# A change to a kernel

A Trainium2 kernel in raw Bass. Each change is traced through the code before it is run; then its result is given, and at the end why.

## The inputs

From the reference program:

~~~python
D_MODEL = 1024
BATCH = 1
SEQ = 256
DEPTH = 2
BLOCK = 128
EPS = 1e-6
ROPE_BASE = 10000.0
MLA_HEADS = 8
MLA_NOPE = 64
MLA_ROPE = 32
MLA_V = 64
MLA_Q_RANK = 384
MLA_KV_RANK = 256
RET_HEADS = 8
RET_DK = 64
RET_DV = 128
SWA_HEADS = 16
SWA_KV_HEADS = 2
SWA_DIM = 64
WINDOW = 128
SB_HEADS = 8
SB_DIM = 64
D_FF = 3584
N_EXPERTS = 8
TOP_K = 2
MOE_BLOCK = 256
AB_SPLITS = (MLA_Q_RANK, MLA_KV_RANK, MLA_ROPE, RET_HEADS * RET_DK, RET_HEADS * RET_DK, RET_HEADS * RET_DV, RET_HEADS * RET_DV)
AB_IN = sum(AB_SPLITS)
AB_MIX = MLA_HEADS * MLA_V + RET_HEADS * RET_DV
CD_SPLITS = (SWA_HEADS * SWA_DIM, SWA_KV_HEADS * SWA_DIM, SWA_KV_HEADS * SWA_DIM, SB_HEADS * SB_DIM, SB_HEADS * SB_DIM, SB_HEADS * SB_DIM)
CD_IN = sum(CD_SPLITS)
CD_MIX = SWA_HEADS * SWA_DIM + SB_HEADS * SB_DIM
kernel_name = "hybrid_mla_retention_swa_stickbreak_moe"
_drawn_inputs = setup_inputs
def setup_inputs(seed: int = 0) -> dict:
    key = jax.random.key(seed)
    ks = iter(jax.random.split(key, 32))
    NE = (DEPTH + 1) // 2
    NO = DEPTH // 2
    def w(shape, fan_in):
        return jax.random.normal(next(ks), shape, jnp.float32) * (fan_in ** -0.5)
    def gain(shape):
        return 1.0 + 0.02 * jax.random.normal(next(ks), shape, jnp.float32)
    return {
        'x': jax.random.normal(next(ks), (BATCH, SEQ, D_MODEL), jnp.float32),
        'ab_norm': gain((NE, D_MODEL)),
        'ab_w_in': w((NE, D_MODEL, AB_IN), D_MODEL),
        'mla_q_norm': gain((NE, MLA_Q_RANK)),
        'mla_w_uq': w((NE, MLA_Q_RANK, MLA_HEADS * (MLA_NOPE + MLA_ROPE)), MLA_Q_RANK),
        'mla_kv_norm': gain((NE, MLA_KV_RANK)),
        'mla_w_ukv': w((NE, MLA_KV_RANK, MLA_HEADS * (MLA_NOPE + MLA_V)), MLA_KV_RANK),
        'ret_gn': gain((NE, RET_HEADS * RET_DV)),
        'ab_w_out': w((NE, AB_MIX, D_MODEL), AB_MIX),
        'ffn_norm': gain((NE, D_MODEL)),
        'ffn_w_gate': w((NE, D_MODEL, D_FF), D_MODEL),
        'ffn_w_up': w((NE, D_MODEL, D_FF), D_MODEL),
        'ffn_w_down': w((NE, D_FF, D_MODEL), D_FF),
        'cd_norm': gain((NO, D_MODEL)),
        'cd_w_in': w((NO, D_MODEL, CD_IN), D_MODEL),
        'swa_sinks': 0.5 * jax.random.normal(next(ks), (NO, SWA_HEADS), jnp.float32),
        'cd_w_out': w((NO, CD_MIX, D_MODEL), CD_MIX),
        'moe_norm': gain((NO, D_MODEL)),
        'moe_router': w((NO, D_MODEL, N_EXPERTS), D_MODEL),
        'moe_w_gate': w((NO, N_EXPERTS, D_MODEL, D_FF), D_MODEL),
        'moe_w_up': w((NO, N_EXPERTS, D_MODEL, D_FF), D_MODEL),
        'moe_w_down': w((NO, N_EXPERTS, D_FF, D_MODEL), D_FF),
        'final_norm': gain((D_MODEL,)),
    }
def setup_inputs(seed=0):
    import zlib
    import numpy as np
    out = dict(_drawn_inputs(seed))
    spreads = {}
    factors = {'mla_q_norm': 8.0,
     'mla_kv_norm': 3.275,
     'ret_gn': 3.955,
     'cd_norm': 3.147,
     'swa_sinks': 26.665,
     'final_norm': 7.989,
     'ffn_norm': 3.0,
     'moe_norm': 4.513}
    for name, (base, spread) in spreads.items():
        noise = np.random.default_rng([zlib.crc32(name.encode()), seed]).standard_normal(out[name].shape)
        drawn = base * np.exp(spread * noise) if base else spread * noise
        out[name] = __import__('jax').numpy.asarray(drawn.astype(out[name].dtype))
    for name, factor in factors.items():
        out[name] = (out[name] * factor).astype(out[name].dtype)
    return out
~~~

## The kernel

This version passes the check below. Parts that the changes do not touch are left out, as marked.

~~~python
from contextlib import ExitStack
import concourse.bass as bass
from concourse import mybir
F32 = mybir.dt.float32
F32R = mybir.dt.float32r
I32 = mybir.dt.int32
U32 = mybir.dt.uint32
ALU = mybir.AluOpType
ACT = mybir.ActivationFunctionType
AX = mybir.AxisListType.X
P = 128
TB = 2
D = 1024
KD = D // P
# ... lines 15 to 17 left out
RET_H, RET_DK, RET_DV = 8, 64, 128
AB_IN = 3744
A_KV, A_KR, A_RQK, A_RV, A_RG = 384, 640, 672, 1696, 2720
MLA_H, MLA_D, NOPE = 8, 96, 64
CD_IN = 2816
SWA_H, SWA_KV, HD = 16, 2, 64
C_SK, C_SV, C_BQ, C_BK, C_BV = 1024, 1152, 1280, 1792, 2304
SB_H = 8
MIX = 1536
KM = MIX // P
FF = 3584
FC = 512
NFC = FF // FC
NE = 8
CAP = 128
PLACES = 96
PARTS = 3
AB_UNITS = 32
UNIT = 1024
NBUF = 4
SLOT = 2048
SLOT_BYTES = SLOT * 4
# ... lines 40 to 42 left out
U_CD_IN = U_FFN + 12 * NFC
CD_UNITS = 22
U_CD_OUT = U_CD_IN + CD_UNITS
U_MOE = U_CD_OUT + KM
MOE_SLOTS = 14
# ... lines 48 to 53 left out
    ident=128, g_ab=8, eps=8, incl=128, negones=128, ones=128, before=128, strict=128, iota=328, cos_m=64, sin_m=64,
    cos_r=128, sin_r=128, causal=384, dist=384, sb_neg=384, lower8=64, g_lat=5, g_mix=12,
    g_ffn=8, g_cd=8, g_one=12, g_moe=8, sinks=16, tok=2, spare=1)
CONST_AT, _at = {}, 0
for _name, _w in CONST_WIDTHS.items():
    CONST_AT[_name] = _at
# ... lines 60 to 62 left out
def trunk(nc, x, consts, decay_t, ab_w_in, w_uq, w_ukv, ab_w_out, f_gate, f_up, f_down,
          cd_w_in, cd_w_out, router, m_gate, m_up, m_down, moe_gain, final_gain, out):
    with ExitStack() as ctx:
        base = 16640
        def place(name, shape, dt=F32, at=None):
            return nc.alloc_sbuf_tensor_at(name, shape, dt, offset=base + at)[tuple(slice(None) for _ in shape)]
        H_AT, XN_AT, XT_AT, SPLIT_AT = 0, 8192, 16384, 32768
        RING_AT = SPLIT_AT + 32768
        CONST_BYTES = 4 * NCONST
        CONST_OFF = RING_AT + 7 * SLOT_BYTES
        ROW = 256
        ARENA = (base + CONST_OFF + CONST_BYTES + 1024 + ROW - 1) // ROW * ROW - base
        SMALL = ARENA - 1024
        RINGB_AT = (229344 - 7 * SLOT_BYTES) // ROW * ROW - base
        assert RINGB_AT >= ARENA + 19968, (RINGB_AT, ARENA)
        h = place("h", [P, TB, D], at=H_AT)
        xn = place("xn", [P, TB, D], at=XN_AT)
        xT_both = place("xT_both", [P, 2, KD, 256], F32R, at=XT_AT)
        xT_hi, xT_lo = xT_both[:, 0], xT_both[:, 1]
        xT32 = place("xT32", [P, KD, 256], at=XT_AT)
        xT32_at = [(k + 4) % KD for k in range(KD)]
        w_hi = place("w_hi", [P, NBUF, UNIT], F32R, at=SPLIT_AT)
        w_lo = place("w_lo", [P, NBUF, UNIT], F32R, at=SPLIT_AT + 16384)
        ring_low = place("ring_low", [P, 7 * SLOT], at=RING_AT)
        ring = [ring_low[:, s * SLOT:s * SLOT + SLOT] for s in range(7)]
# ... lines 88 to 90 left out
        def const(name, a=0, b=None):
            o = CONST_AT[name]
            return cst[:, o + a:o + (CONST_WIDTHS[name] if b is None else b)]
# ... lines 94 to 145 left out
        xe_hi = place("xe_hi", [P, KD, CAP], F32R, at=XT_AT)
        xe_lo = place("xe_lo", [P, KD, CAP], F32R, at=XT_AT + 8192)
        eh = [place(f"eh{i}", [PLACES, FC], at=ARENA + 2048 * i) for i in range(2)]
        hT_hi = [place(f"hT_hi{i}", [P, 4, P], F32R, at=(ARENA + 4096, XT_AT + 4096)[i]) for i in range(2)]
        hT_lo = [place(f"hT_lo{i}", [P, 4, P], F32R, at=(ARENA + 6144, XT_AT + 6144)[i]) for i in range(2)]
        squares = place("squares", [P, D], at=XT_AT)
        g_moe_row = place("g_moe_row", [P, D], at=XT_AT + 12288)
        y_hi = place("y_hi", [PLACES, D], F32R, at=ARENA + 8192)
# ... lines 154 to 160 stand in the diff
        row_to = place("row_to", [PLACES, 1], U32, at=ARENA + 13504)
        gate_next = place("gate_next", [P, 1], at=ARENA + 13536)
        place_gate = place("place_gate", [PLACES, 1], at=ARENA + 13568)
        spare_row = place("spare_row", [P, 1], at=ARENA + 13600)
        h_rows = nc.dram_tensor("h_rows", (256 + CAP, D), F32).ap()
        xn_rows = nc.dram_tensor("xn_rows", (256, D), F32).ap()
        pickT = place("pickT", [PLACES, TB, P], F32R, at=ARENA + 14336)
        rt = place("rt", [P, 1024], at=ARENA + 15360)
# ... lines 169 to 174 stand in the diff
        snk, rsm = small[:, 116:148], small[:, 148:180]
        pb = [ctx.enter_context(nc.psum_tensor(f"bank{i}", [P, 512], F32))[:, :] for i in range(8)]
        def sem(name):
            return ctx.enter_context(nc.semaphore(name))
        slot_full = [sem(f"slot_full{s}") for s in range(MOE_SLOTS)]
        hi_ready, split_ready, unit_used = (sem(n) for n in ("hi_ready", "split_ready", "unit_used"))
        dve_step, act_step = sem("dve_step"), sem("act_step")
        tables_in = sem("tables_in")
        consts_in, decay_in, router_in, gain_in, g_moe_in, rows_scaled, out_done = (
            sem(n) for n in ("consts_in", "decay_in", "router_in", "gain_in", "g_moe_in", "rows_scaled",
                             "out_done"))
        y_left, zero_set = sem("y_left"), sem("zero_set")
        sq_done, rms_done, rstd_done, xn_done, xT_banked, xT_hi_done, xT_done, h_done = (
            sem(n) for n in ("sq_done", "rms_done", "rstd_done", "xn_done", "xT_banked", "xT_hi_done",
                             "xT_done", "h_done"))
        ab_evac = sem("ab_evac")
        fill_set = sem("fill_set")
        x_in = [sem(f"x_in{half}") for half in range(2)]
# ... lines 193 to 200 left out
        s_banked, nm_done, exp_done, pT_banked, pT_done, pv_done = (
            sem(n) for n in ("s_banked", "nm_done", "exp_done", "pT_banked", "pT_done", "pv_done"))
        mla_out = sem("mla_out")
        ret_banked, ret_decayed, ret_out, gn_var, gn_sd, gn_out = (
            sem(n) for n in ("ret_banked", "ret_decayed", "ret_out", "gn_var", "gn_sd", "gn_out"))
        f_silu, f_prod, f_hi_done, f_lo_done, f_gsum, f_usum, f_gpart, f_upart = (
            sem(n) for n in ("f_silu", "f_prod", "f_hi_done", "f_lo_done", "f_gsum", "f_usum", "f_gpart",
                             "f_upart"))
        f_left = sem("f_left")
        out0_half, f_diag_done, f_row_banked, f_row_done, f_gated = (
            sem(n) for n in ("out0_half", "f_diag_done", "f_row_banked", "f_row_done", "f_gated"))
        out1_upper = sem("out1_upper")
        cd_evac, cT_banked, cT_act, cT_dve, p_done = (
            sem(n) for n in ("cd_evac", "cT_banked", "cT_act", "cT_dve", "p_done"))
        z_banked, ln_done, sp_done, acc_banked, t_done, a_done, sb_pv = (
            sem(n) for n in ("z_banked", "ln_done", "sp_done", "acc_banked", "t_done", "a_done",
                             "sb_pv"))
        logits_banked, shifted, exp_logits, sel_done, pos_banked, count_done = (
            sem(n) for n in ("logits_banked", "shifted", "exp_logits", "sel_done", "pos_banked", "count_done",))
# ... lines 220 to 225 stand in the diff
            sc_banked, sc_done = (
                sem("e_" + n) for n in ("gather_banked", "gather_hi", "gathered", "pgt_banked", "silu", "prod",
                                        "h_banked", "hT", "hT_lo", "y", "sc_banked", "sc_done"))
        posm = rt[:, 0:16].rearrange("p (e t) -> p e t", t=TB)
        class Steps:
            def __init__(self, sem, eng=None):
                self.sem, self.n, self.eng = sem, 0, eng
            def __call__(self, ins):
                self.n += 1
                ins.then_inc(self.sem, 1)
            def settle(self):
                self.eng.wait_ge(self.sem, self.n)
        vs, as_ = Steps(dve_step), Steps(act_step)
        def f32(ap):
            return ap.bitcast(F32)
        def bc(ap, n, at=1):
            shape = list(ap.shape)
            shape.insert(at, n)
            return ap.unsqueeze(at).to_broadcast(shape)
        def mm3(out_, a_hi, a_lo, b_hi, b_lo, first, last, **kw):
            nc.tensor.matmul(out_, a_hi, b_hi, start=first, stop=False, **kw)
            nc.tensor.matmul(out_, a_hi, b_lo, start=False, stop=False, **kw)
            return nc.tensor.matmul(out_, a_lo, b_hi, start=False, stop=last, **kw)
# ... lines 249 to 256 left out
        def sums_of_squares(act, use, by_block):
            for tb in range(TB):
                if use:
                    act.wait_ge(h_done, 4 * use - (2 * (1 - tb) if by_block else 0))
                nc.scalar.activation(xn[:, tb, :], h[:, tb, :], ACT.Square,
                                     accum_out=ss[:, tb:tb + 1]).then_inc(sq_done, 1)
            act.wait_ge(sq_done, 2 * use + 2)
            nc.scalar.activation(rms, ss, ACT.Sqrt, bias=const("eps", 0, 1), scale=1.0 / D).then_inc(rms_done, 1)
        def inverse_rms(dve, use):
            dve.wait_ge(rms_done, use + 1)
            nc.vector.reciprocal(rstd, rms).then_inc(rstd_done, 1)
        def turned_act(act, use, gain, dst, ks=range(KD)):
            for k in ks:
                act.wait_ge(xT_banked, 4 * use + k // 2 + 1)
                nc.scalar.activation(dst[:, k, :], norm_bank(use, k), ACT.Copy,
                                     scale=const(gain, k, k + 1)).then_inc(xT_hi_done, 1)
        def turned_dve(dve, use, gain, ks=range(KD)):
# ... lines 274 to 278 left out
        def norm_bank(use, k):
            return pb[{2: (2, 3, 4, 6), 3: (6, 7, 2, 3)}.get(use, (4, 5, 6, 7))[k // 2]][:, (k % 2) * 256:(k % 2) * 256 + 256]
        def norm_pe(pe, use, ks=range(KD)):
# ... lines 282 to 805 left out
        def cd_load(sp, j):
# ... lines 807 to 810 left out
            src = cd_w_in[0].rearrange("(k p) n -> p k n", p=P)[:, ks, col:col + width]
            sp.dma_start(ring[s][:, :].rearrange("p (k n) -> p k n", n=width), src).then_inc(slot_full[s], 16)
        def out1_load(sp, i):
            s = OUT1_SLOTS[i][0]
            n, h = OUT1_LOADS[i]
            src = cd_w_out[0, 512 * h:512 * h + 512, 512 * n:512 * n + 512].rearrange("(k p) n -> p k n", p=P)
# ... lines 817 to 840 left out
        def pt_bank(i):
            return pb[5 if i == SWA_H - 1 else 6][:, 0:384]
        def mixT1_lo(k):
# ... lines 844 to 849 stand in the diff
                for tb in range(TB):
                    bank, scale = pb[2 * (c % 2) + tb], rstd[:, tb:tb + 1]
                    if c == 0:
                        nc.scalar.activation(kdup[:, tb, :].rearrange("p (g r d) -> p g r d", g=2, r=2),
                                             bc(bank[:, 0:P].rearrange("p (g d) -> p g d", d=HD), 2, 2),
                                             ACT.Copy, scale=scale)
                        ins = nc.scalar.activation(sv1[:, tb, :], bank[:, P:256], ACT.Copy, scale=scale)
                    else:
                        dst = (None, sq1[:, tb, 0:512], sq1[:, tb, 512:1024], bqk1[:, tb, 0:512],
# ... lines 859 to 861 left out
            def cT_out(r, scale):
                act.wait_ge(cT_banked, r + 1)
                b = T_BLOCKS[r]
                nc.scalar.activation(cT[:, b:b + 2, :].rearrange("p b t -> p (b t)"), pb[T_BANKS[r]], ACT.Copy,
                                     scale=scale).then_inc(cT_act, 1)
            def exponentials(i):
# ... lines 868 to 870 left out
                for t, (a, b) in enumerate(((0, 129), (129, 386))):
                    nc.scalar.activation(p_sb1[i % 2][:, a:b], s_sb1[i % 2][:, a:b], ACT.Exp, scale=-1.0,
                                         bias=nm[:, 2 * i + t:2 * i + t + 1],
                                         accum_out=sm[:, 2 * i + t:2 * i + t + 1]).then_inc(exp_done, 1)
# ... lines 875 to 901 left out
            for d in range(L1_UNITS):
# ... lines 903 to 925 left out
                if d == 0:
                    sums_of_squares(act, 2, False)
                    nc.scalar.preload_act_table_set("natural_log_exp_and_others")
                    act.wait_ge(rstd_done, 3)
# ... lines 930 to 936 left out
                if d == 13:
                    cT_out(4, 0.125)
                if d == 17:
# ... lines 940 to 945 stand in the diff
                nc.vector.tensor_scalar(xT32[:, xT32_at[k], :], norm_bank(3, k), const("g_moe", k, k + 1), None,
                                        ALU.mult).then_inc(xT_hi_done, 1)
        def l1_dve(dve):
# ... lines 949 to 988 left out
                    nc.vector.tensor_tensor(v, v, bc(const("before"), 2), ALU.mult).then_inc(sp_done, 1)
# ... lines 990 to 995 left out
            for d in range(L1_UNITS):
# ... lines 997 to 1026 left out
                    normalised(swa_at(d, 1))
                if d == 12:
                    cT_out(3)
                if d == 16:
# ... lines 1031 to 1036 stand in the diff
                for tb in range(TB):
                    if (n, tb) == (1, 0):
                        dve.wait_ge(out1_upper, 1)
                    if (n, tb) == (1, 1):
                        x32_dve(dve, range(4))
                        dve.wait_ge(unit_used, U_CD_OUT + KM + NBUF)
                    nc.vector.tensor_tensor(h[:, tb, w], h[:, tb, w], pb[OUT1_BANKS[n][tb]], ALU.add).then_inc(h_done, 1)
        def l1_pe(pe):
            def project(d):
                pe.wait_ge(split_ready, U_CD_IN + d + 1)
# ... lines 1047 to 1049 left out
                buf = (U_CD_IN + d) % NBUF
# ... lines 1051 to 1068 left out
            def output(d):
                n, kp = OUT1_ORDER[d - CD_UNITS]
                buf = (U_CD_IN + d) % NBUF
# ... lines 1072 to 1079 left out
                for i in range(4):
                    kk, tb = (i % 2, i // 2) if ends else (i // 2, i % 2)
# ... lines 1082 to 1227 left out
        def f_hi(act, kind, c, first, units=range(4)):
# ... lines 1229 to 1238 left out
        def f_lo(dve, kind, first, units=range(4)):
# ... lines 1240 to 1281 left out
        def f_down_pe(pe, first, start, stop, fT_hi=fT_hi, fT_lo=fT_lo):
# ... lines 1283 to 1369 left out
                nc.vector.tensor_scalar(f_diag[:, tb, :], const("ident"), rstd[:, tb:tb + 1], None,
                                        ALU.mult).then_inc(f_diag_done, 1)
# ... lines 1372 to 1378 left out
            nc.tensor.matmul(pb[7][:, 0:256], const("ones"), f_diag.rearrange("p b t -> p (b t)"), start=True,
                             stop=True).then_inc(f_row_banked, 1)
# ... lines 1381 to 1447 left out
        M_BEFORE = [loaded[s] for s in range(MOE_SLOTS)]
        def m_loaded(m, q):
            s = m_slot[m]
            return slot_full[s], 16 * (3 * q + (M_BEFORE[s] + m // MOE_SLOTS + 1))
# ... lines 1452 to 1480 left out
        def moe_sp(sp, part):
            n, q0 = len(plan), NE * part
# ... lines 1483 to 1490 left out
        def m_src(m, u):
            return ring[m_slot[m]][:, u * UNIT:u * UNIT + UNIT]
        def m_units(item):
            n0 = 4 * items.index(item)
            return [(n // 2, n % 2, n, (U_MOE + n) % NBUF) for n in range(n0, n0 + 4)]
        def m_hi(act, item, q, units=slice(0, 4)):
            for m, u, n, buf in m_units(item)[units]:
                hi_unit(act, m_src(m, u), buf, UNIT, m_loaded(m, q), UPE * q + (U_MOE + n))
        def m_lo(dve, item, q, units=slice(0, 4)):
            for m, u, n, buf in m_units(item)[units]:
                lo_unit(dve, m_src(m, u), buf, UNIT, UPE * q + (U_MOE + n))
        LAST = NFC - 1
        def gather_act(act, r, q):
            act.wait_ge(gather_banked, 2 * q + (r + 1))
            nc.scalar.activation(xe_hi[:, 4 * r:4 * r + 4, :].rearrange("p k t -> p (k t)"), pb[2 + r],
                                 ACT.Copy).then_inc(gather_hi, 1)
        def gather_dve(dve, r, q):
            dve.wait_ge(gather_hi, 2 * q + (r + 1))
            nc.vector.tensor_tensor(xe_lo[:, 4 * r:4 * r + 4, :].rearrange("p k t -> p (k t)"), pb[2 + r],
                                    f32(xe_hi[:, 4 * r:4 * r + 4, :].rearrange("p k t -> p (k t)")),
                                    ALU.subtract).then_inc(gathered, 1)
        def gather_pe(pe, r):
            for kk in range(4):
                k = 4 * r + kk
                for tb in range(TB):
                    ins = nc.tensor.matmul(pb[2 + r][:, kk * P:kk * P + P], xn[:, tb, k * P:k * P + P],
                                           pick[:, tb, :], start=tb == 0, stop=tb == 1)
            ins.then_inc(gather_banked, 1)
        def turn_rows(pe, r):
            for kk in range(4):
                k = 4 * r + kk
                ins = nc.tensor.transpose(pb[2 + r][:, kk * P:kk * P + P], xe_rows[:, k * P:k * P + P],
                                          const("ident"))
            ins.then_inc(gather_banked, 1)
        def one(e):
# ... lines 1526 to 1532 stand in the diff
            for tb in range(TB):
                ins = nc.tensor.matmul(pb[7][:, 0:NE + 1], pick[:, tb, :], tok_gate[:, tb, :], start=tb == 0,
                                       stop=tb == 1)
            ins.then_inc(rows_banked, 1)
        def rows_dve(dve, e, q, part):
            dve.wait_ge(rows_banked, q + 1)
            found = pb[7][:, 0:1]
            nc.vector.tensor_scalar(spare_row, found, 0.0, const("spare"), ALU.is_equal, ALU.mult).then_inc(spare_done, 1)
# ... lines 1541 to 1543 left out
            nc.vector.scalar_tensor_tensor(out=row_next, in0=found, scalar=-1.0, in1=spare_row, op0=ALU.add,
                                           op1=ALU.add).then_inc(rows_done, 1)
        def moe_gp(gp, part):
            q0 = NE * part
            if part:
                gp.wait_ge(sc_done, 4 * part + 4)
# ... lines 1550 to 1572 left out
        def moe_act(act, part):
# ... lines 1574 to 1577 left out
            def turned(c, q):
# ... lines 1579 to 1585 left out
            def spare_zero():
                for t in hT_hi + hT_lo:
                    nc.scalar.activation(t[:, :, PLACES:P], const("ident").rearrange("p (j t) -> p j t", j=4), ACT.Copy,
                                         scale=0.0).then_inc(zero_set, 1)
            def outputs(q, last):
                act.wait_ge(row_ready, q + 1)
                for n in range(2):
# ... lines 1593 to 1596 left out
                    dst = y_hi if last else y_rows
                    nc.scalar.activation(dst[:, n * 512:n * 512 + 512], pb[4 + n][0:PLACES], ACT.Copy,
                                         scale=place_gate).then_inc(y_scaled, 1)
            def expert(e, q, last):
# ... lines 1601 to 1616 left out
                m_hi(act, ("g", 0), q + 1, slice(3, 4))
                m_hi(act, ("u", 0), q + 1)
                silu_(0, q + 1)
# ... lines 1620 to 1628 stand in the diff
            with act.Fori(0, NE - 1) as e:
                expert(e, e + q0, False)
            most = fullest(act, part)
            expert(NE - 1, q0 + NE - 1, True)
            if part:
                act.wait_ge(sc_done, 4 * part + 8)
            return most
        def moe_dve(dve, part):
            def product(c, q):
                dve.wait_ge(*m_used("u", c, q))
                dve.wait_ge(e_silu, 7 * q + (c + 1))
                nc.vector.tensor_tensor(eh[c % 2], eh[c % 2], pb[2 * (c % 2) + 1][0:PLACES], ALU.mult).then_inc(e_prod, 1)
            def rest(c, q):
                dve.wait_ge(hT_done, 7 * q + (c + 1))
                nc.vector.tensor_tensor(hT_lo[c % 2][:, :, 0:PLACES],
                                        pb[6][:, 0:4 * PLACES].rearrange("p (j t) -> p j t", j=4),
                                        f32(hT_hi[c % 2][:, :, 0:PLACES]), ALU.subtract).then_inc(hT_lo_done, 1)
# ... lines 1646 to 1652 left out
            def add():
# ... lines 1654 to 1658 left out
            def expert(e, q, last):
# ... lines 1660 to 1692 left out
                for r in range(2):
                    gather_dve(dve, r, q + 1)
                m_lo(dve, ("g", 0), q + 1)
                m_lo(dve, ("u", 0), q + 1)
            q0 = NE * part
# ... lines 1698 to 1708 stand in the diff
            most = fullest(dve, part)
            expert(NE - 1, q0 + NE - 1, True)
            dve.wait_ge(sc_done, 4 * part + 8)
            return most
        def moe_pe(pe, part):
            def gate_up(kind, c, q, units=slice(0, 4)):
                bank = pb[2 * (c % 2) + (kind == "u")]
                for m, u, n, buf in m_units((kind, c))[units]:
                    pe.wait_ge(split_ready, UPE * q + (U_MOE + n + 1))
# ... lines 1718 to 1722 left out
                    ins.then_inc(unit_used, 1)
# ... lines 1724 to 1744 left out
            def down_last(q):
                pe.wait_ge(hT_lo_done, 7 * q + (LAST + 1))
                units = m_units(("d", LAST))
                for t, nn in ((0, 0), (0, 1), (1, 0), (1, 1), (2, 0), (3, 0), (2, 1), (3, 1)):
                    m, u, n, buf = units[t]
# ... lines 1750 to 1776 left out
                            ins = nc.tensor.transpose(pb[7][0:PLACES, tb * P:tb * P + P], pick[:, tb, 0:PLACES], const("ident"))
# ... lines 1778 to 1797 left out
            def first(q):
                pe.wait_ge(gathered, 2 * q + 1)
                pe.wait_ge(e_prod, 7 * q + 1)
                gate_up("g", 0, q, slice(0, 2))
# ... lines 1802 to 1815 stand in the diff
            with pe.Fori(0, NE - 1) as e:
                expert(e + q0, False)
# ... lines 1818 to 1834 stand in the diff
                for k in range(4, KD):
                    ins = nc.tensor.transpose(norm_bank(3, k)[:, tb * P:tb * P + P], h[:, tb, k * P:k * P + P],
                                              const("ident"))
                    if tb and k % 2:
                        ins.then_inc(xT_banked, 1)
            pe.wait_ge(router_in, 16)
            turn_right(0)
# ... lines 1842 to 1895 stand in the diff
                                              in0=pb[5][:, 0:16].rearrange("p (t e) -> p t e", t=TB), scalar=1.0,
# ... lines 1897 to 1902 stand in the diff
            nc.vector.tensor_copy(cnt_i[:, 0:1], cmax).then_inc(count_done, 1)
            for tb in range(TB):
                vs(nc.vector.tensor_scalar(shf[:, tb * NE:tb * NE + NE], l3[:, tb, :], lmax[:, tb:tb + 1],
# ... lines 1906 to 1912 stand in the diff
            vs.settle()
            vs(nc.vector.tensor_reduce(den, num.rearrange("p (t e) -> p t e", e=NE), AX, ALU.add))
            vs.settle()
# ... lines 1916 to 1926 left out
        def last_root(act, part):
            nc.scalar.preload_act_table(ACT.Sqrt)
            for tb in range(TB):
# ... lines 1930 to 1932 left out
                nc.scalar.activation(rms[:, tb:tb + 1], ss[:, tb:tb + 1], ACT.Sqrt, bias=const("eps", 0, 1),
                                     scale=1.0 / D).then_inc(rms_done, 1)
# ... lines 1935 to 1944 left out
        def _(sp):
# ... lines 1946 to 2013 left out
            sp.wait_ge(split_ready, U_CD_OUT)
            m_load(sp, m_slot.index(2), 0)
            sp.wait_ge(unit_used, U_CD_OUT + NBUF)
            sp.dma_start(g_moe_row, moe_gain).then_inc(g_moe_in, 16)
            sp.wait_ge(split_ready, U_CD_OUT + 2)
            m_load(sp, m_slot.index(3), 0)
            sp.wait_ge(pv_done, MLA_H + SWA_H)
            m_load(sp, m_slot.index(9), 0)
            for s, last in ((4, 5), (5, 6), (6, 8)):
                sp.wait_ge(split_ready, U_CD_OUT + last)
                m_load(sp, m_slot.index(s), 0)
            sp.wait_ge(sb_pv, SB_H)
            for s in (10, 11, 12):
                m_load(sp, m_slot.index(s), 0)
# ... lines 2028 to 2033 stand in the diff
                sp.wait_ge(xn_done, tb + 1)
                sp.dma_start(out[0, tb * P:tb * P + P, :], xn[:, tb, :]).then_inc(out_done, 16)
            sp.wait_ge(out_done, 32)
# ... lines 2037 to 2042 stand in the diff
                turned_act(act, 0, "g_ab", xT_hi, range(2 * d, 2 * d + 2))
                l0_hi(act, d)
            turned_act(act, 0, "g_ab", xT_hi, range(6, KD))
# ... lines 2046 to 2069 left out
        def _(gp):
            overflow(gp, moe_gp, moe_gp(gp, 0))
        @block.tensor
# ... lines 2073 to 2078 stand in the diff
            norm_pe(pe, 0)
            l0_pe(pe)
            ffn_pe(pe)
# ... lines 2082 to 2085 left out
        def _(dve):
            vs.eng = dve
            nc.vector.memset(fill, 1.0).then_inc(fill_set, 1)
# ... lines 2089 to 2094 stand in the diff
            dve.wait_ge(consts_in, 16)
            for d in range(3):
                turned_dve(dve, 0, "g_ab", range(2 * d, 2 * d + 2))
# ... lines 2098 to 2148 left out
    lg = np.log1p(-(2.0 ** (-5.0 - np.arange(RET_H))))
# ... lines 2150 to 2182 left out
~~~

## The check

Each version is built for the chip and then run in the instruction-level simulator with its race detector on. The run must end, and the outputs must be finite and agree with the reference within bounds. A version can fail by a data race, a semaphore race, a deadlock, NaN or inf, wrong values, a read of memory that it has not written, or a refusal by the build. The simulator fills memory that was never written with NaN and refuses most reads of bytes that still belong to an earlier tile. The race detector takes semaphore waits and drains, with what follows from them, as order. Queue order serves between TensorE's matmuls and transposes, except in the row-tile case below; on another engine it does not order a compute instruction's write after an earlier compute instruction's read, whatever the distance. It also counts as data races, when nothing orders them, two engines on one PSUM bank and 32-partition quadrant, reads included; two matmuls from different row tiles of one tiling mode into one bank and quadrant; and two Pool instructions in which different Q7 cores both read or both write the same 16 partitions, the cores being counted from each operand's start partition. A wait on an engine's compute instruction covers its earlier compute instructions. Most reads of SBUF or PSUM bytes last written under another tensor's name are refused, padding included.

## Change 1, to the kernel above

~~~diff
--- before.py
+++ after.py
@@ -154,7 +154,8 @@
         y_rows = place("y_rows", [PLACES, D], at=ARENA + 8192)
         xe_rows = place("xe_rows", [P, D], at=XT_AT + 12288)
         y_lo = place("y_lo", [PLACES, D], F32R, at=XT_AT + 12288)
-        pick = place("pick", [P, TB, CAP], at=ARENA + 12288)
+        pick_r = place("pick_r", [P, TB, CAP], F32R, at=ARENA + 12288)
+        pick = pick_r.bitcast(F32)
         tok_gate = place("tok_gate", [P, TB, NE + 1], at=ARENA + 13312)
         row_from = place("row_from", [P, 1], U32, at=ARENA + 13440)
         row_next = place("row_next", [P, 1], U32, at=ARENA + 13472)
@@ -169,6 +170,17 @@
         cnt_i = place("cnt_i", [P, 2], I32, at=ARENA + 19456)
         fgain = place("fgain", [P, D], at=CONST_OFF + 4 * CONST_AT["causal"])
         router_sb = place("router_sb", [P, KD, NE], at=SMALL + 768)
+        PRE_HI_AT = (CONST_OFF + 4 * (CONST_AT["cos_m"] + 40), ARENA, ARENA + 4096, XN_AT)
+        pre_hi = [place(f"pre_hi{n}", [P, UNIT], F32R, at=at) for n, at in enumerate(PRE_HI_AT)]
+        pre_lo = [place(f"pre_lo{n}", [P, UNIT], F32R, at=RINGB_AT + 4096 * n) for n in range(4)]
+        h_hi = place("h_hi", [P, TB, D], F32R, at=SPLIT_AT)
+        h_lo = place("h_lo", [P, TB, D], F32R, at=SPLIT_AT + 16384)
+        unread = place("unread", [P, D], at=SPLIT_AT + 8192)
+        first_rows = place("first_rows", [P, D], at=XT_AT + 4096)
+        place_rstd = place("place_rstd", [P, 1], at=ARENA + 13632)
+        sel_r = place("sel_r", [P, 16], F32R, at=ARENA + 15360 + 4 * 336)
+        strict_r = place("strict_r", [P, P], F32R, at=ARENA + 15360 + 4 * 512)
+        ones_r = place("ones_r", [P, P], F32R, at=ARENA + 15360 + 4 * 640)
         ss, rms, rstd = small[:, 0:2], small[:, 2:4], small[:, 4:6]
         ss4, rs4, ri4 = small[:, 8:12], small[:, 12:16], small[:, 16:20]
         mx, nm, sm = small[:, 20:52], small[:, 52:84], small[:, 84:116]
@@ -220,6 +232,11 @@
         pick_done, y_scaled, pickT_done = (sem(n) for n in ("pick_done", "y_scaled", "pickT_done"))
         rows_banked, spare_done, rows_done, row_ready, gates_done = (
             sem(n) for n in ("rows_banked", "spare_done", "rows_done", "row_ready", "gates_done"))
+        early_hi_done, early_lo_done, h_hi_done, h_lo_done, x32_act, exact_set, rstd_banked, rstd_set = (
+            sem(n) for n in ("early_hi_done", "early_lo_done", "h_hi_done", "h_lo_done", "x32_act", "exact_set",
+                             "rstd_banked", "rstd_set"))
+        first_banked, first_scaled, first_turned, first_hi, first_lo = (
+            sem("first_" + n) for n in ("banked", "scaled", "turned", "hi", "lo"))
         h_out, xn_out, rows_in, added, row_free, h_back = (
             sem(n) for n in ("h_out", "xn_out", "rows_in", "added", "row_free", "h_back"))
         gather_banked, gather_hi, gathered, pgt_banked, e_silu, e_prod, h_banked, hT_done, hT_lo_done, y_done, \
@@ -844,6 +861,8 @@
             return mixT1_lo_swa[:, k, :] if k < 8 else mixT1_lo_sb[:, k - 8, :]
         def mixT1_bank(k):
             return pb[SWA_BANK if k < 8 else SB_BANK][:, 0:256]
+        def pre_src(n):
+            return ring[7 + n // 2][:, (n % 2) * UNIT:(n % 2) * UNIT + UNIT]
         def l1_act(act):
             def evac(c):
                 act.wait_ge(unit_used, U_CD_IN + CHUNK_END[c] + NBUF)
@@ -940,6 +959,10 @@
                     cT_out(6, 0.125)
                 if d == 20:
                     cT_out(8, 1.0)
+                if d == 27:
+                    act.wait_ge(nm_done, MLA_H + SWA_H)
+                    act.wait_ge(slot_full[7], 16)
+                    nc.scalar.activation(pre_hi[0], pre_src(0), ACT.Copy).then_inc(early_hi_done, 1)
         def x32_dve(dve, ks):
             for k in ks:
                 dve.wait_ge(xT_banked, 12 + k // 2 + 1)
@@ -1031,6 +1054,13 @@
                     cT_out(5)
                 if d == 20:
                     cT_out(7)
+                if d == 27:
+                    dve.wait_ge(early_hi_done, 1)
+                    nc.vector.tensor_tensor(pre_lo[0], pre_src(0), f32(pre_hi[0]), ALU.subtract).then_inc(early_lo_done, 1)
+            for n in range(1, 4):
+                dve.wait_ge(hi_ready, U_MOE + n + 1)
+                nc.vector.tensor_tensor(pre_lo[n], pre_src(n), f32(pre_hi[n]), ALU.subtract).then_inc(
+                    split_ready, 2 if n == 1 else 1)
             dve.wait_ge(unit_used, U_CD_OUT + KM - 1 + NBUF)
             for n in range(2):
                 w = slice(n * 512, n * 512 + 512)
@@ -1526,7 +1556,7 @@
             return slice(e, e + 1) if isinstance(e, int) else bass.ds(e, 1)
         def prepare_pick(dve, e, part):
             for tb in range(TB):
-                nc.vector.tensor_scalar(pick[:, tb, :], const("iota", PLACES * part + 1, PLACES * part + CAP + 1),
+                nc.vector.tensor_scalar(pick_r[:, tb, :], const("iota", PLACES * part + 1, PLACES * part + CAP + 1),
                                         posm[:, one(e), tb], None, ALU.is_equal).then_inc(pick_done, 1)
         def rows_pe(pe, q):
             pe.wait_ge(pick_done, 2 * q + 2)
@@ -1620,9 +1650,9 @@
             q0 = NE * part
             if part:
                 m_hi(act, ("g", 0), q0)
-            for r in range(2):
-                gather_act(act, r, q0)
-            m_hi(act, ("u", 0), q0)
+                for r in range(2):
+                    gather_act(act, r, q0)
+            m_hi(act, ("u", 0), q0, slice(0 if part else 2, 4))
             silu_(0, q0)
             if not part:
                 spare_zero()
@@ -1698,11 +1728,16 @@
             if part:
                 prepare_pick(dve, 0, part)
                 m_lo(dve, ("g", 0), q0)
-            for r in range(2):
-                gather_dve(dve, r, q0)
-            if not part:
+                for r in range(2):
+                    gather_dve(dve, r, q0)
+                m_lo(dve, ("u", 0), q0)
+            else:
                 gates(dve)
-            m_lo(dve, ("u", 0), q0)
+                m_lo(dve, ("u", 0), 0, slice(2, 3))
+                dve.wait_ge(unit_used, U_MOE + 4 + NBUF)
+                rows_scale(dve, 0)
+                m_lo(dve, ("u", 0), 0, slice(3, 4))
+                rows_scale(dve, 1)
             rows_dve(dve, 0, q0, part)
             with dve.Fori(0, NE - 1) as e:
                 expert(e, e + q0, False)
@@ -1802,14 +1837,16 @@
                 pe.wait_ge(gathered, 2 * q + 2)
                 gate_up("g", 0, q, slice(2, 4))
             q0 = NE * part
-            pe.wait_ge(rows_scaled, TB)
-            pe.wait_ge(pick_done, 2 * q0 + 2)
-            pe.wait_ge(sc_done, 4 * part + 4)
             if part:
+                pe.wait_ge(rows_scaled, TB)
+                pe.wait_ge(pick_done, 2 * q0 + 2)
+                pe.wait_ge(sc_done, 4 * part + 4)
                 pe.wait_ge(y_done, 2 * part)
-            for r in range(2):
-                gather_pe(pe, r)
-            first(q0)
+                for r in range(2):
+                    gather_pe(pe, r)
+                first(q0)
+            else:
+                first_pe(pe)
             pe.wait_ge(gates_done, 1)
             rows_pe(pe, q0)
             gate_up("u", 0, q0)
@@ -1818,17 +1855,22 @@
             most = fullest(pe, part)
             expert(q0 + NE - 1, True)
             return most
-        lg, gt, eq, rank, sel = (rt[:, a:b] for a, b in ((36, 52), (64, 192), (192, 320), (320, 336), (336, 352)))
+        lg, gt, eq, gt_eq, rank = (rt[:, a:b] for a, b in ((36, 52), (64, 192), (192, 320), (64, 320), (320, 336)))
+        sel = sel_r.bitcast(F32)
         lmax, shf, ex, num, den, rden, cmax, pos1 = (
             rt[:, a:b] for a, b in ((352, 354), (356, 372), (372, 388), (388, 404), (404, 406), (406, 408),
                                     (408, 409), (412, 428)))
         def route_pe(pe):
             def logits(ks):
                 for k in ks:
-                    pe.wait_ge(xT_hi_done, 3 * KD + k + 1)
+                    if k < 6:
+                        pe.wait_ge(xT_hi_done, 3 * KD + k + 1)
+                    else:
+                        pe.wait_ge(x32_act, k - 5)
                     for tb in range(TB):
-                        ins = nc.tensor.matmul(pb[tb][:, 0:NE], xT32[:, xT32_at[k], tb * P:tb * P + P],
-                                               router_sb[:, k, :], start=k == 0, stop=k == KD - 1)
+                        ins = nc.tensor.matmul(pb[4][:, tb * NE:tb * NE + NE], xT32[:, xT32_at[k], tb * P:tb * P + P],
+                                               router_sb[:, k, :], start=(k, tb) == (0, 0), stop=k == KD - 1,
+                                               skip_group_check=True)
                 return ins
             def turn_right(tb):
                 pe.wait_ge(h_done, 11 + tb)
@@ -1842,54 +1884,121 @@
             logits(range(2))
             turn_right(1)
             logits(range(2, KD)).then_inc(logits_banked, 1)
+            pe.wait_ge(exact_set, 2)
             pe.wait_ge(sel_done, 1)
-            s0, s1 = sel[:, 0:NE], sel[:, NE:2 * NE]
-            nc.tensor.matmul(pb[5][:, 0:16], const("strict"), sel, start=True, stop=False, skip_group_check=True)
-            nc.tensor.matmul(pb[5][:, 8:16], const("ones"), s0, start=False, stop=False, skip_group_check=True)
-            nc.tensor.matmul(pb[5][:, 16:24], const("ones"), s0, start=False, stop=False, skip_group_check=True)
-            nc.tensor.matmul(pb[5][:, 16:24], const("ones"), s1, start=False, stop=True,
+            nc.tensor.matmul(pb[5][:, 0:16], strict_r, sel_r, start=True, stop=False, skip_group_check=True)
+            for a in (8, 16):
+                nc.tensor.matmul(pb[5][:, a:a + 8], ones_r, sel_r[:, 0:NE], start=False, stop=False,
+                                 skip_group_check=True)
+            nc.tensor.matmul(pb[5][:, 16:24], ones_r, sel_r[:, NE:2 * NE], start=False, stop=True,
                              skip_group_check=True).then_inc(pos_banked, 1)
+        def first_pe(pe):
+            pe.wait_ge(pick_done, 2)
+            pe.wait_ge(rstd_done, 4)
+            for tb in range(TB):
+                ins = nc.tensor.matmul(pb[0][:, 0:1], pick[:, tb, :], rstd[:, tb:tb + 1], start=tb == 0, stop=tb == 1)
+            ins.then_inc(rstd_banked, 1)
+            for r in range(2):
+                w = slice(512 * r, 512 * r + 512)
+                for tb in range(TB):
+                    pe.wait_ge(h_lo_done, 2 * tb + r + 1)
+                    nc.tensor.matmul(pb[6 + r], pick_r[:, tb, :], h_hi[:, tb, w], start=tb == 0, stop=False)
+                    ins = nc.tensor.matmul(pb[6 + r], pick_r[:, tb, :], h_lo[:, tb, w], start=False, stop=tb == 1)
+                ins.then_inc(first_banked, 1)
+            for k in range(KD):
+                if k % 4 == 0:
+                    pe.wait_ge(first_scaled, k // 4 + 1)
+                ins = nc.tensor.transpose(pb[2 + k // 4][:, (k % 4) * P:(k % 4) * P + P],
+                                          first_rows[:, k * P:k * P + P], const("ident"))
+                if k % 2:
+                    ins.then_inc(first_turned, 1)
+            for n in range(4):
+                pe.wait_ge(first_lo, n + 1)
+                pe.wait_ge(early_lo_done, 1)
+                pe.wait_ge(split_ready, U_MOE + n + 1)
+                for kk in range(2):
+                    k, w = 2 * n + kk, slice(kk * 512, kk * 512 + 512)
+                    ins = mm3(pb[0], xe_hi[:, k, :], xe_lo[:, k, :], pre_hi[n][:, w], pre_lo[n][:, w], k == 0,
+                              k == KD - 1)
+                ins.then_inc(unit_used, 1)
+        def early_up(n):
+            m, u, _, buf = m_units(("u", 0))[n]
+            return m, m_src(m, u), buf
         def route_act(act):
+            for n in range(1, 4):
+                act.wait_ge(unit_used, U_CD_OUT + 8 + NBUF)
+                act.wait_ge(slot_full[7 + n // 2], 16 * (M_BEFORE[7 + n // 2] + 1))
+                nc.scalar.activation(pre_hi[n], pre_src(n), ACT.Copy).then_inc(hi_ready, 2 if n == 1 else 1)
             nc.scalar.preload_act_table(ACT.Sqrt)
-            for tb in range(TB):
+            act.wait_ge(z_banked, SB_H)
+            for dst, name in ((strict_r, "strict"), (ones_r, "ones")):
+                nc.scalar.activation(dst, const(name), ACT.Copy).then_inc(exact_set, 1)
+            def square_sums(tb):
+                act.wait_ge(unit_used, U_CD_OUT + 9 + NBUF)
                 act.wait_ge(h_done, 11 + tb)
-                nc.scalar.activation(xn[:, tb, :], h[:, tb, :], ACT.Square,
-                                     accum_out=ss[:, tb:tb + 1]).then_inc(sq_done, 1)
+                act.wait_ge(sq_done, 6 + tb)
+                nc.scalar.activation(unread, h[:, tb, :], ACT.Square, accum_out=ss[:, tb:tb + 1]).then_inc(sq_done, 1)
+            def rounded(tb, w):
+                act.wait_ge(unit_used, U_CD_OUT + 11 + tb + NBUF)
+                nc.scalar.activation(h_hi[:, tb, w], h[:, tb, w], ACT.Copy).then_inc(h_hi_done, 1)
+            square_sums(0)
+            rounded(0, slice(0, D))
+            rounded(1, slice(0, 512))
+            act.wait_ge(h_done, 12)
+            rounded(1, slice(512, D))
+            for k in (6, 7):
+                act.wait_ge(xT_banked, 12 + k // 2 + 1)
+                nc.scalar.activation(xT32[:, xT32_at[k], :], norm_bank(3, k), ACT.Copy,
+                                     scale=const("g_moe", k, k + 1)).then_inc(x32_act, 1)
+            square_sums(1)
             act.wait_ge(sq_done, 8)
             nc.scalar.activation(rms, ss, ACT.Sqrt, bias=const("eps", 0, 1), scale=1.0 / D).then_inc(rms_done, 1)
-            m_hi(act, ("g", 0), 0)
+            for n in range(2):
+                m, src, buf = early_up(n)
+                act.wait_ge(*m_loaded(m, 0))
+                act.wait_ge(unit_used, U_CD_OUT + 9 + n + NBUF)
+                nc.scalar.activation(w_hi[:, buf, :], src, ACT.Copy).then_inc(hi_ready, 1)
+            nc.scalar.preload_act_table(ACT.Exp)
+            for j in range(4):
+                act.wait_ge(first_turned, j + 1)
+                nc.scalar.activation(xe_hi[:, 2 * j:2 * j + 2, :].rearrange("p k t -> p (k t)"),
+                                     pb[2 + j // 2][:, (j % 2) * 256:(j % 2) * 256 + 256], ACT.Copy).then_inc(first_hi, 1)
             act.wait_ge(shifted, 1)
             nc.scalar.activation(ex, shf, ACT.Exp).then_inc(exp_logits, 1)
+        def rows_scale(dve, tb):
+            nc.vector.scalar_tensor_tensor(out=xn[:, tb, :], in0=h[:, tb, :], scalar=rstd[:, tb:tb + 1],
+                                           in1=g_moe_row, op0=ALU.mult, op1=ALU.mult).then_inc(rows_scaled, 1)
+        def early_lo(dve, n):
+            _, src, buf = early_up(n)
+            dve.wait_ge(hi_ready, U_MOE + 4 + n + 1)
+            nc.vector.tensor_tensor(w_lo[:, buf, :], src, f32(w_hi[:, buf, :]), ALU.subtract).then_inc(split_ready, 1)
         def route_dve(dve):
-            x32_dve(dve, range(4, KD))
-            inverse_rms(dve, 3)
-            dve.wait_ge(rstd_done, 4)
-            dve.wait_ge(g_moe_in, 16)
-            def rows_scale(tb):
-                nc.vector.scalar_tensor_tensor(out=xn[:, tb, :], in0=h[:, tb, :], scalar=rstd[:, tb:tb + 1],
-                                               in1=g_moe_row, op0=ALU.mult, op1=ALU.mult).then_inc(rows_scaled, 1)
-            rows_scale(0)
+            def rest(tb, r):
+                w = slice(512 * r, 512 * r + 512)
+                dve.wait_ge(h_hi_done, 1 if tb == 0 else 2 + r)
+                nc.vector.tensor_tensor(h_lo[:, tb, w], h[:, tb, w], f32(h_hi[:, tb, w]),
+                                        ALU.subtract).then_inc(h_lo_done, 1)
+            rest(0, 0)
+            x32_dve(dve, range(4, 6))
+            rest(0, 1)
+            rest(1, 0)
             dve.wait_ge(logits_banked, 1)
-            for tb in range(TB):
-                vs(nc.vector.tensor_copy(lg[:, tb * NE:tb * NE + NE], pb[tb][:, 0:NE]))
+            vs(nc.vector.tensor_copy(lg, pb[4][:, 0:16]))
             vs.settle()
             l3 = lg.rearrange("p (t i) -> p t i", i=NE)
-            for tb in range(TB):
-                l = l3[:, tb, :]
-                g3 = gt[:, 64 * tb:64 * tb + 64].rearrange("p (j i) -> p j i", i=NE)
-                e3 = eq[:, 64 * tb:64 * tb + 64].rearrange("p (j i) -> p j i", i=NE)
-                vs(nc.vector.tensor_tensor(g3, bc(l, NE, 1), bc(l, NE, 2), ALU.is_gt))
-                vs(nc.vector.tensor_tensor(e3, bc(l, NE, 1), bc(l, NE, 2), ALU.is_equal))
+            for o, op in ((gt, ALU.is_gt), (eq, ALU.is_equal)):
+                vs(nc.vector.tensor_tensor(o.rearrange("p (t j i) -> p t j i", t=TB, i=NE), bc(l3, NE, 2), bc(l3, NE, 3),
+                                           op))
             vs.settle()
             vs(nc.vector.tensor_tensor(eq.rearrange("p (t n) -> p t n", t=TB), eq.rearrange("p (t n) -> p t n", t=TB),
                                        bc(const("lower8"), TB, 1), ALU.mult))
             vs.settle()
-            vs(nc.vector.tensor_tensor(gt, gt, eq, ALU.add))
+            vs(nc.vector.tensor_reduce(rank, gt_eq.rearrange("p (q j i) -> p j q i", q=2, i=NE),
+                                       mybir.AxisListType.XY, ALU.add))
             vs.settle()
-            vs(nc.vector.tensor_reduce(rank, gt.rearrange("p (j i) -> p j i", i=NE), AX, ALU.add))
-            vs.settle()
-            nc.vector.tensor_scalar(sel, rank, 2.0, None, ALU.is_lt).then_inc(sel_done, 1)
-            rows_scale(1)
+            nc.vector.tensor_scalar(sel_r, rank, 2.0, None, ALU.is_lt).then_inc(sel_done, 1)
+            inverse_rms(dve, 3)
+            rest(1, 1)
             dve.wait_ge(sel_done, 1)
             dve.wait_ge(pos_banked, 1)
             vs(nc.vector.scalar_tensor_tensor(out=posm.rearrange("p e t -> p t e"),
@@ -1897,6 +2006,22 @@
                                               in1=sel.rearrange("p (t e) -> p t e", t=TB), op0=ALU.add, op1=ALU.mult))
             vs.settle()
             prepare_pick(dve, 0, 0)
+            early_lo(dve, 0)
+            dve.wait_ge(rstd_banked, 1)
+            nc.vector.tensor_copy(place_rstd, pb[0][:, 0:1]).then_inc(rstd_set, 1)
+            dve.wait_ge(g_moe_in, 16)
+            dve.wait_ge(rstd_set, 1)
+            for r in range(2):
+                w = slice(512 * r, 512 * r + 512)
+                dve.wait_ge(first_banked, r + 1)
+                nc.vector.scalar_tensor_tensor(out=first_rows[:, w], in0=pb[6 + r], scalar=place_rstd,
+                                               in1=g_moe_row[:, w], op0=ALU.mult, op1=ALU.mult).then_inc(first_scaled, 1)
+            for j in range(4):
+                dve.wait_ge(first_hi, j + 1)
+                hi_ = xe_hi[:, 2 * j:2 * j + 2, :].rearrange("p k t -> p (k t)")
+                nc.vector.tensor_tensor(xe_lo[:, 2 * j:2 * j + 2, :].rearrange("p k t -> p (k t)"),
+                                        pb[2 + j // 2][:, (j % 2) * 256:(j % 2) * 256 + 256], f32(hi_),
+                                        ALU.subtract).then_inc(first_lo, 1)
             vs(nc.vector.tensor_reduce(cmax, pb[5][:, 16:24], AX, ALU.max))
             vs(nc.vector.tensor_reduce(lmax, l3, AX, ALU.max))
             vs.settle()
@@ -1906,7 +2031,7 @@
                                            rstd[:, tb:tb + 1], ALU.subtract, ALU.mult))
             vs.settle()
             dve.sem_inc(shifted, 1)
-            m_lo(dve, ("g", 0), 0)
+            early_lo(dve, 1)
         def gates(dve):
             dve.wait_ge(exp_logits, 1)
             vs(nc.vector.tensor_tensor(num, ex, sel, ALU.mult))
@@ -2028,6 +2153,7 @@
             for s, last in ((0, 11), (1, 12)):
                 sp.wait_ge(split_ready, U_CD_OUT + last)
                 m_load(sp, m_slot.index(s), 0)
+            sp.wait_ge(unit_used, U_MOE + 4 + NBUF)
             sp.dma_start(fgain, final_gain).then_inc(gain_in, 16)
             overflow(sp, moe_sp, moe_sp(sp, 0))
             for tb in range(TB):
@@ -2037,6 +2163,7 @@
         @block.scalar
         def _(act):
             as_.eng = act
+            act.sem_inc(gather_hi, 2)
             nc.scalar.preload_act_table(ACT.Sqrt)
             act.wait_ge(consts_in, 16)
             for d in range(3):
@@ -2073,6 +2200,7 @@
         def _(pe):
             pe.sem_inc(unit_used, NBUF)
             pe.sem_inc(h_banked, 1)
+            pe.sem_inc(gather_banked, 2)
             pe.wait_ge(fill_set, 1)
             for n in (512, 512, P):
                 nc.tensor.matmul(pb[0][:, 0:n], fill[:, 0:P], fill[:, 0:n], start=True, stop=True)
@@ -2089,6 +2217,7 @@
             dve.sem_inc(f_lo_done, 2)
             dve.sem_inc(f_prod, 2)
             dve.sem_inc(e_prod, 1)
+            dve.sem_inc(gathered, 2)
             dve.sem_inc(sc_done, 4)
             dve.sem_inc(y_scaled, 2)
             dve.sem_inc(row_free, 1)
~~~

### Trace

1. The diff in order.
   - `pick_r` is added, with `pick` as its bitcast.
   - New tiles: `pre_hi`/`pre_lo`, `h_hi`/`h_lo` over the split buffers, `unread`, `first_rows`, `place_rstd`, and exact matrices in `rt`.
   - New semaphores: `early_*`, `h_*_done`, `x32_act`, `exact_set`, `rstd_*`, `first_*`.
   - `pre_src(n)` reads ring slots 7 and 8.
   - Units 0 to 3 of ("g",0) are split early, and `hi_ready`/`split_ready` rise by 2 at n=1.
   - `moe_act`, `moe_dve` and `moe_pe` skip the first gather when `part` is 0.
   - Logits move to bank 4, and the rank becomes one XY reduction.
   - `first_pe` uses banks 0, 2, 3, 6 and 7. `route_act` and `route_dve` feed it.
   - SP waits on `unit_used` before `fgain`. Three semaphores get an initial 2.

2. Do the split counts still agree? U_MOE = U_CD_OUT + 12. ACT raises `hi_ready` to U_MOE+2, +3, +4 for n=1, 2, 3. DVE waits for U_MOE+2, +3, +4 and raises `split_ready` the same way. Unit 0 has `early_hi_done` and `early_lo_done`, and PE waits for the latter. `early_up` then gives +5 and +6, and `m_hi(..., slice(2, 4))` gives +7 and +8. On DVE, `early_lo(0)`, `early_lo(1)`, slice(2,3) and slice(3,4) match. The counts close.

3. Can ring slots 7 and 8 be refilled while PE still needs `pre_lo`? `pre_lo[n]` lies at RINGB_AT+4096n, seemingly on top of its own source. The placement of the upper ring is left out. A subtract onto identical addresses is elementwise. A refill keyed on `split_ready` would come too soon, but the added `sp.wait_ge(unit_used, U_MOE + 4 + NBUF)` stands before `moe_sp`. All four units have been read by then. The same wait protects `pre_hi[0]` from `fgain`. Closed.

4. Do `h_hi`, `h_lo` and `unread` overlap live split buffers? If U_FFN is 44, as 32+12 suggests (its line is left out), U_CD_OUT is 150 and U_MOE is 162, each 2 mod 4. `unread` is hi buffer 2, last used by output unit 8; its wait is U_CD_OUT+9+NBUF. `h_hi[:, 0]` is buffer 0, used by unit 10, with wait +11. `h_hi[:, 1]` is buffer 1, used by unit 11, with wait +12. `early_up` takes buffers 2 and 3 after `sq_done` 8 and waits +9 and +10. Remaining up units 2 and 3 take buffers 0 and 1 only after first-gate units have been used, hence after PE read `h_hi`. Closed.

5. Does `rows_scale(0)` overwrite `pre_hi[3]` at XN_AT? DVE first waits `unit_used` U_MOE+4+NBUF, so PE's n=3 is complete. `g_moe_row` is read before `rows_done`. The gather into `xe_rows` is in left-out lines; rows cannot be named before `rows_done`.

6. Logits in bank 4: the start at (k,tb)=(0,0) clears the bits of the bank. The tb=1 group's first product has start false and overwrites its clear columns. The Trainium skill's PSUM page describes that single-first idiom for disjoint columns. k=0..5 use `xT_hi_done` 25..30, and k=6, 7 use `x32_act` 1, 2. `sq_done` reaches 8 and `rms_done` reaches 4. Values close. `sel` is written through `sel_r`, so the bitcast has written bytes.

7. `first_pe`, start. Bank 0 takes the rstd gather, and DVE copies it to `place_rstd`. PE's later gate start in bank 0 waits `first_lo` 1, which follows that copy on DVE. Banks 6 and 7 are filled one at a time, with `first_banked` raised after each; DVE reads bank 6 at 1 and bank 7 at 2. PE transposes go to banks 2 and 3, so no conflict arises there. `first_rows` at XT_AT+4096 covers xT32 slots 4..7, whose reads end before `logits_banked`. Closed.

8. `first_pe`, transposes. `pb[2 + k // 4][:, (k % 4) * P:...]` puts k=0, 1 in bank 2 columns 0..255, k=2, 3 in bank 2 columns 256..511, and k=4..7 in bank 3. The only wait is under `if k % 4 == 0`. The signal is `if k % 2: ins.then_inc(first_turned, 1)`. Thus k=1 raises `first_turned` to 1 and PE goes to k=2 and k=3 with no wait.
   ACT at j=0 does `act.wait_ge(first_turned, j + 1)`, met at 1, and reads `pb[2 + j // 2][:, (j % 2) * 256:...]`, which is bank 2 columns 0..255. Is there an edge from that read to PE's k=2 transpose, or from k=3 to the read? PE does not wait on `first_hi` before k=2, and ACT needs only 1. Neither edge exists. All 128 partitions are used, so all quadrants are shared.

9. Do disjoint columns excuse this? The Trainium skill's PSUM page says that collisions go by bank and 32-partition quadrant, whatever columns are touched. The check says the same, reads included. They do not.

10. The same place with DVE. At j=0 DVE waits `first_hi` 1 and reads bank 2 columns 0..255. ACT at j=1 waits `first_turned` 2 and reads bank 2 columns 256..511. ACT has no wait on `first_lo`, so two engines read bank 2 unordered. Bank 3 repeats it at j=2 and j=3: ACT is released at 3 while k=6 and k=7 may still be written. The former `gather_act` waited for a whole bank, and each bank had one ACT read before DVE's.

11. Can the run stop earlier? DVE reaches the `first_hi` waits after `first_scaled`, PE needs only `first_scaled` for its transposes, and ACT's earlier steps do not depend on them. No cycle shows. Layer-1 tenants of ARENA and XN_AT under `pre_hi[1..3]` are in left-out lines, so nothing rests on them. Operand types of the new matmuls pair F32R with F32R and F32 with F32.

12. Forecast. Values, counts and space appear sound, so the build and the arithmetic should get through. The fault expected first is the unordered access to PSUM bank 2: ACT's half-bank copy against PE's k=2, 3 transposes, followed by ACT against DVE on the same bank. No semaphore closes either, so a detector based on waits should report it.

Verdict before the run: it fails with a data race (chance of passing: 7 in 100).

### Result

The version failed with a data race.

~~~text
PsumBankConflict: PSUM bank conflict (core 0): Activation READ(bank2) and the earlier PE WRITE(bank2) both use PSUM bank 2, partitions 0-31, and nothing orders them: the earlier instruction is PE instruction #2688 and engine Activation is only synchronized with PE instructions through #2686.
Prior Instruction I-8182 :  PE Matmult out=[dt.float32@bank2_set+384:[[512, 128], [1, 128]]] in=[dt.float32@cst_63_set:[[2784, 128], [1, 128]], dt.float32@first_rows_161_set+384:[[1024, 128], [1, 128]]] start_tensor_calc=True stop_tensor_calc=True is_transpose=True tile_size=(128, 128) tile_position=(0, 0)  update:S[first_turned]++1
Current Instruction I-2510 : ACT Activation wait:S[first_turned]>=1 out=[dt.float32r@xe_hi_123_set:[[1024, 128], [1, 256]]] in=[dt.float32@bank2_set:[[512, 128], [1, 256]], 0, 1, 0] func=ActivationFunctionType.Copy  update:S[first_hi]++1
~~~

## Trying a fix

Step 8 found this: PE #2688 is the k=3 transpose (bank2+384), unordered with ACT's j=0 read, released at `first_turned` 1 (#2686). Step 10's ACT-DVE overlap needs curing too. Each half-bank wait must cover its whole bank: counts 2, 2, 4, 4, needing no left-out bank's tenancy.

~~~diff
--- before.py
+++ after.py
@@ -1961,5 +1961,5 @@
             nc.scalar.preload_act_table(ACT.Exp)
             for j in range(4):
-                act.wait_ge(first_turned, j + 1)
+                act.wait_ge(first_turned, 2 * (j // 2) + 2)
                 nc.scalar.activation(xe_hi[:, 2 * j:2 * j + 2, :].rearrange("p k t -> p (k t)"),
                                      pb[2 + j // 2][:, (j % 2) * 256:(j % 2) * 256 + 256], ACT.Copy).then_inc(first_hi, 1)
@@ -2018,5 +2018,5 @@
                                                in1=g_moe_row[:, w], op0=ALU.mult, op1=ALU.mult).then_inc(first_scaled, 1)
             for j in range(4):
-                dve.wait_ge(first_hi, j + 1)
+                dve.wait_ge(first_hi, 2 * (j // 2) + 2)
                 hi_ = xe_hi[:, 2 * j:2 * j + 2, :].rearrange("p k t -> p (k t)")
                 nc.vector.tensor_tensor(xe_lo[:, 2 * j:2 * j + 2, :].rearrange("p k t -> p (k t)"),
~~~

ACT now reads bank 2 or 3 only after all four transposes into it, and DVE reads it only after both ACT copies; the engines can still work on different banks. PE needs no `first_lo` before its last transpose and ACT none before its last copy, so the counts 2 and 4 are reached without a cycle. The remaining risk is a hidden later fault, likely in handovers whose left-out lines the change relies on. Chance of passing: 77 in 100.

The patched version passed the check.

The pass confirms both waits together; neither was run alone, and nothing was run on a chip. They cure the fault with order the bank needs. Given up is the half-bank handover: ACT cannot copy one half while PE fills the other, nor can DVE read one half while ACT reads the other. "Each half-bank wait must cover its whole bank" is too strong: with the counts of change 1, PE could instead wait for `first_lo` of a bank's first pair before it writes the second pair, a cure that was not run. The feared later fault did not show.

## Why change 1 failed

The deciding rule is that two engines on one PSUM bank and 32-partition quadrant need an order, whatever the columns, reads included. The check and the Trainium skill's PSUM page both state it.

Before the change, `gather_banked` rose once per bank and `gather_dve` waited for ACT's only copy of that bank.

A run on a chip could go wrong: that page says overlapping accesses raise `PSUM_COLLISION`, and colliding reads mostly return wrong data. Whether the two overlap in time there is not shown.

The trace in hindsight. The forecast was right. Step 8 decided it, by finding that `first_turned` rises at k=1 and that PE goes on into the same bank without waiting; step 9 supplied the bank rule.

Step 10's second overlap, between ACT and DVE, is not in the message. The patched version removes it as well, since DVE waits for both ACT copies of a bank, so no run shows it alone.

Step 3's "seemingly on top of its own source" and step 4's `U_FFN` of 44 rest on left-out lines. Step 11 leaves open, for the same reason, the layer-1 tenants under `pre_hi[1..3]`, on whose last uses those writes depend. The patched version keeps those lines, and its pass shows only that the checker found no fault there.

To carry over. When a bank-wide handoff is cut into half-bank signals, check whether the producer still writes, or a consumer on another engine still reads, the other half of that PSUM bank: disjoint columns do not separate two engines in one bank and quadrant.
